# A change to a kernel

A Trainium2 kernel in raw Bass. Each change is traced through the code before it is run; then its result is given, and at the end why.

## The inputs

From the reference program:

~~~python
D_MODEL = 2048
BATCH = 1
SEQ = 256
DEPTH = 1
A_HEADS = 16
A_HEAD_DIM = 128
A_KV_RANK = 256
IDX_HEADS = 16
IDX_DIM = 64
TOPK_MAX = 256
Q_BLOCK = 128
M_HEADS = 8
M_QK_DIM = 128
M_V_DIM = 256
M_CHUNK = 64
N_GROUPS = 4
EXPERTS_PER_GROUP = 4
N_EXPERTS = N_GROUPS * EXPERTS_PER_GROUP
TOP_K_IN_GROUP = 2
EXPERT_FF = 512
PLE_DIM = 256
LN_EPS = 1e-5
DN_ALPHA = (2 * DEPTH) ** 0.25
DN_BETA = (8 * DEPTH) ** -0.25
_SPLITS = (
    ('a_q', A_HEADS * A_HEAD_DIM),
    ('a_ckv', A_KV_RANK),
    ('i_q', IDX_HEADS * IDX_DIM),
    ('i_k', IDX_DIM),
    ('i_w', IDX_HEADS),
    ('m_q', M_HEADS * M_QK_DIM),
    ('m_k', M_HEADS * M_QK_DIM),
    ('m_v', M_HEADS * M_V_DIM),
    ('m_o', M_HEADS * M_V_DIM),
    ('m_i', M_HEADS),
    ('m_f', M_HEADS),
    ('g_a', D_MODEL),
    ('g_m', D_MODEL),
)
IN_WIDTH = sum(n for _, n in _SPLITS)
kernel_name = 'hybrid_dsa_mlstm_hmoe_deepnorm'
F32 = jnp.float32
_drawn_inputs = setup_inputs
def setup_inputs(seed: int = 0) -> dict:
    key = jax.random.key(seed)
    ks = jax.random.split(key, 24)
    def w(k, shape, fan_in, scale=1.0):
        return jax.random.normal(k, shape, F32) * (scale * fan_in ** -0.5)
    def noise(k, shape, s):
        return jax.random.normal(k, shape, F32) * s
    return {
        'x': jax.random.normal(ks[0], (BATCH, SEQ, D_MODEL), F32),
        'p': jax.random.normal(ks[1], (DEPTH, BATCH, SEQ, PLE_DIM), F32),
        'w_in': w(ks[2], (DEPTH, D_MODEL, IN_WIDTH), D_MODEL),
        'kv_norm': 1.0 + noise(ks[3], (DEPTH, A_KV_RANK), 0.02),
        'w_ukv': w(ks[4], (DEPTH, A_KV_RANK, 2 * A_HEAD_DIM), A_KV_RANK),
        'm_i_bias': noise(ks[5], (DEPTH, M_HEADS), 0.1),
        'm_f_bias': 3.0 + noise(ks[6], (DEPTH, M_HEADS), 0.5),
        'w_proj_a': w(ks[7], (DEPTH, A_HEADS * A_HEAD_DIM, D_MODEL), A_HEADS * A_HEAD_DIM),
        'w_proj_m': w(ks[8], (DEPTH, M_HEADS * M_V_DIM, D_MODEL), M_HEADS * M_V_DIM),
        'w_out': w(ks[9], (DEPTH, D_MODEL, D_MODEL), D_MODEL, DN_BETA),
        'ln1_g': 1.0 + noise(ks[10], (DEPTH, D_MODEL), 0.02),
        'ln1_b': noise(ks[11], (DEPTH, D_MODEL), 0.02),
        'w_grp': w(ks[12], (DEPTH, D_MODEL, N_GROUPS), D_MODEL),
        'b_grp': noise(ks[13], (DEPTH, N_GROUPS), 0.01),
        'w_exp': w(ks[14], (DEPTH, D_MODEL, N_EXPERTS), D_MODEL),
        'b_exp': noise(ks[15], (DEPTH, N_EXPERTS), 0.01),
        'w_gate': w(ks[16], (DEPTH, N_EXPERTS, D_MODEL, EXPERT_FF), D_MODEL),
        'w_up': w(ks[17], (DEPTH, N_EXPERTS, D_MODEL, EXPERT_FF), D_MODEL),
        'w_down': w(ks[18], (DEPTH, N_EXPERTS, EXPERT_FF, D_MODEL), EXPERT_FF, DN_BETA),
        'w_ple': w(ks[19], (DEPTH, PLE_DIM, D_MODEL), PLE_DIM, DN_BETA),
        'w_ple_gate': w(ks[20], (DEPTH, D_MODEL, D_MODEL), D_MODEL),
        'ln2_g': 1.0 + noise(ks[21], (DEPTH, D_MODEL), 0.02),
        'ln2_b': noise(ks[22], (DEPTH, D_MODEL), 0.02),
    }
def setup_inputs(seed=0):
    import zlib
    import numpy as np
    out = dict(_drawn_inputs(seed))
    spreads = {}
    factors = {'kv_norm': 8.0,
     'b_grp': 26.759,
     'b_exp': 32.25,
     'ln2_g': 7.636,
     'ln2_b': 7.802,
     'm_i_bias': 3.492}
    for name, (base, spread) in spreads.items():
        noise = np.random.default_rng([zlib.crc32(name.encode()), seed]).standard_normal(out[name].shape)
        drawn = base * np.exp(spread * noise) if base else spread * noise
        out[name] = __import__('jax').numpy.asarray(drawn.astype(out[name].dtype))
    for name, factor in factors.items():
        out[name] = (out[name] * factor).astype(out[name].dtype)
    return out
~~~

## The kernel

This version passes the check below. Parts that the changes do not touch are left out, as marked.

~~~python
from contextlib import ExitStack
import concourse.bass as bass
from concourse import mybir
F32 = mybir.dt.float32
F32R = mybir.dt.float32r
I32 = mybir.dt.int32
ALU = mybir.AluOpType
ACT = mybir.ActivationFunctionType
AX = mybir.AxisListType.X
P = 128
NT = 2
TOK = NT * P
D = 2048
KT = D // P
NC = 512
HEADS, DH = 16, 128
RANK = 256
IH, ID = 16, 64
MH, MQ, MV = 8, 128, 256
GROUPS, EPG, FF = 4, 4, 512
NE = GROUPS * EPG
# ... lines 22 to 27 left out
C_Q, C_IDX, C_MQ, C_MV, C_MO, C_IF, C_GA = 0, 2048, 3408, 5456, 7504, 9552, 9568
# ... lines 29 to 31 left out
T_IDX, T_MQ, T_Q, T_MV, T_MO, T_MIX, T_OUT, T_END = 0, 3, 7, 11, 15, 19, 35, 39
CAP = P // 2
NP = NE // 2
CHUNKS = 4
UP_SLOTS, DOWN_SLOTS = 8, 4
RING, EARLY = 8, 1
TURN_BANKS = (4, 5, 0, 1)
# ... lines 39 to 47 stand in the diff
LOADS = []
for item in ORDER:
    for slot in range(SLOTS_OF[item[0]]):
        LOADS += [item + (slot, 0), item + (slot, 1)]
        if item + (slot,) in CHUNK_OF:
            LOADS.append(("ple", CHUNK_OF[item + (slot,)], 0, 0))
# ... lines 54 to 60 left out
G_X, G_MQ, G_Q, G_YM, G_MIX = 0, 8, 16, 24, 32
# ... lines 62 to 68 left out
    def __init__(self, eng, sem, base=0):
        self.eng, self.sem, self.base, self.n = eng, sem, base, 0
# ... lines 71 to 74 left out
def build(nc, x, p, w_in, kv_norm, w_ukv, m_i_bias, m_f_bias, w_proj_a, w_proj_m, w_out, ln1_g, ln1_b,
          w_grp, b_grp, w_exp, b_exp, w_gate, w_up, w_down, w_ple, w_ple_gate, ln2_g, ln2_b, out):
    with ExitStack() as ctx:
        ctx.enter_context(nc.allow_non_contiguous_dma(reason="narrow columns and broadcasts"))
        start = (nc.sbuf_base + 63) // 64 * 64
        def at(name, shape, offset, dt=F32):
            return nc.alloc_sbuf_tensor_at(name, [P] + shape, dt, offset=start + offset)
        def sem(name):
            return ctx.enter_context(nc.semaphore(name))
        W32 = at("w_ring", [4, 4, NC], 0)
# ... lines 85 to 88 left out
        Z4 = Z3 + 33024
        ZC = Z4 + 8192
        ZS = ZC + 4096
        xTh = at("xT_hi", [KT, TOK], Z0, F32R)
        xTl = at("xT_lo", [KT, TOK], Z0 + 16384, F32R)
        EW = at("ple_early", [EARLY, D], Z0 + 16384)
# ... lines 95 to 120 left out
        wukv = at("wukv", [2, 2 * DH], Z2 + 25216)
        kvg = at("kv_norm_rows", [RANK], Z2 + 27264)
# ... lines 123 to 132 left out
        XS = at("x_rows", [NT, D], Z3)
# ... lines 134 to 139 left out
        xg = at("xg", [KT, EPG * CAP], Z3)
        SC = at("idx_scores", [NT, TOK], Z4)
        MK = at("key_mask", [NT, TOK], Z4 + 2048)
        kT = at("kT", [TOK], Z4 + 4096)
        V = at("v", [NT, DH], Z4 + 5120)
        DI = at("distance", [NT, TOK], Z4 + 6144)
        ex = at("mlstm_exp", [384], Z4 + 3072)
        wt = at("mlstm_wT", [384], Z4 + 4608)
# ... lines 148 to 154 stand in the diff
        ident = at("ident", [P], ZC)
        identR = at("ident_r", [P], ZC + 512, F32R)
# ... lines 157 to 160 left out
        small = at("small", [768], ZS)
# ... lines 162 to 168 left out
        ift, bif, ut, en = tiny(32), tiny(16), tiny(16), tiny(16)
        dn, rdn = tiny(2), tiny(2)
        bnst, mv2 = tiny(48), tiny(4)
        brt, lgt, rp = tiny(20), tiny(40), tiny(32)
# ... lines 173 to 176 left out
        cg, flagf, tslg = tiny(4), tiny(1), tiny(2 * EPG)
        lgc, lbc, fold = tiny(KT), tiny(KT), tiny(32)
        flag = at("flag", [2], ZS + 3072, I32)
        B = [ctx.enter_context(nc.psum_tensor(f"bank{i}", [P, NC], F32)) for i in range(8)]
        slot_taken = sem("slot_taken")
        landed = [sem(f"w_landed{q}") for q in range(4)]
        hi_ready, lo_ready, slot_free = sem("hi_ready"), sem("lo_ready"), sem("slot_free")
        bank_free = [sem("bank_free0"), sem("bank_free1")]
        tp_ready, tp_hi = sem("tp_ready"), sem("tp_hi")
# ... lines 186 to 191 stand in the diff
        rms_ss, rms_r, kvn_ready = sem("rms_sumsq"), sem("rms_rstd"), sem("kvn_ready")
        kv_T, kv_Tc, kv_mm, kv_c = sem("kv_T"), sem("kv_T_copied"), sem("kv_mm"), sem("kv_copied")
# ... lines 194 to 203 left out
        combined, g_act, g_dve = sem("combined"), sem("gathered_act"), sem("gathered_dve")
# ... lines 205 to 209 left out
        h1_hi, h1_lo, res_gain, res_ready = sem("h1_hi"), sem("h1_lo"), sem("res_gain"), sem("res_ready")
        nmr_ready = sem("nmr_ready")
        ple_in, pT_mm, pT_c, pp_mm, pp_c = sem("ple_in"), sem("pT_mm"), sem("pT_copied"), sem("pp_mm"), sem("pp_copied")
        ple_sig, ple_done, ple_ev = sem("ple_sig"), sem("ple_done"), sem("ple_evac")
        early_in, early_used = [sem(f"early_in{s}") for s in range(EARLY)], sem("early_used")
# ... lines 215 to 217 left out
        sel_ready, selT_mm, selT_c = sem("sel_ready"), sem("selT_mm"), sem("selT_copied")
        g_mm = sem("g_mm")
        e_sig, e_gate, e_hid, e_T, e_Tc = sem("e_sig"), sem("e_gate"), sem("e_hid"), sem("e_T"), sem("e_T_copied")
        y_hi, y_lo, y_mm, y_add = sem("y_hi"), sem("y_lo"), sem("y_mm"), sem("y_add")
# ... lines 222 to 227 left out
        def cols_of(w, c0, width=NC):
            v = w.rearrange("(t p) n -> p t n", p=P)
            return lambda q: v[:, 4 * q:4 * q + 4, bass.ds(c0, width)]
        block = ctx.enter_context(nc.Block())
        @block.sync
        def _(sp):
            def load_tile(t, chunk, width=NC):
                for q in range(4):
                    sp.wait_ge(lo_ready, HALVES * t + 2 * q + 2)
                    sp.sem_inc(slot_taken, 1)
                    sp.dma_start(W32[:, q, :, 0:width], chunk(q)).then_inc(landed[q], 16)
# ... lines 239 to 249 stand in the diff
            load_tiles(T_MV, 8, w_in[0], C_MV)
            with sp.Fori(0, 4) as i:
                load_tile(T_MIX + 4 * i, cols_of(w_in[0], C_GA + NC * i))
                load_tile(T_MIX + 4 * i + 1, cols_of(w_proj_a[0], NC * i))
                load_tile(T_MIX + 4 * i + 2, cols_of(w_in[0], C_GM + NC * i))
                load_tile(T_MIX + 4 * i + 3, cols_of(w_proj_m[0], NC * i))
            load_tiles(T_OUT, 2, w_out[0], 0)
            ple_v = w_ple_gate[0].rearrange("(p t) n -> p t n", p=P)
            sp.wait_ge(slot_free, SLOT_CREDIT + HALVES * (T_MIX + 15))
# ... lines 259 to 270 left out
            def ring_load(m, dst, src):
                if m < 4:
                    sp.wait_ge(lo_ready, HALVES * T_END + 2 * m + 2)
                elif m < RING:
                    sp.wait_ge(slot_free, SLOT_CREDIT + HALVES * T_END)
                else:
                    sp.wait_ge(ring_used, m - RING + 1)
                sp.dma_start(dst, src).then_inc(ring_in[m % RING], 16)
# ... lines 279 to 316 left out
        def _(pl):
# ... lines 318 to 333 left out
            pl.wait_ge(rms_ss, 1)
            g.tensor_tensor(rstd, rstd, mhalf, ALU.pow).then_inc(rms_r, 1)
            pl.wait_ge(sc_used, 2 * IH)
# ... lines 337 to 340 left out
            pl.wait_ge(topk_done, 1)
# ... lines 342 to 345 left out
            pl.wait_ge(tp_free[0], G_YM // 2)
            pl.wait_ge(tp_free[1], G_YM // 2)
            for u in range(8):
                a, h0, q = u // 4, 4 * (u % 4), 4 * (u % 2)
                w = P * (a + 1)
                if u >= 2:
                    pl.wait_ge(pt_T, probs_turned(u - 1))
# ... lines 353 to 356 left out
                g.tensor_tensor(LG[:, q:q + 4, 0:w], LG[:, q:q + 4, 0:w],
                                MK[:, a, 0:w].unsqueeze(1).to_broadcast([P, 4, w]), ALU.add).then_inc(lg_bias, 1)
            def deviation(n):
                pl.wait_ge(var_ready, n)
                g.tensor_tensor(rstd, rstd, mhalf, ALU.pow).then_inc(rstd_ready, 1)
# ... lines 362 to 368 stand in the diff
        @block.tensor
        def _(pe):
            mm = nc.tensor.matmul
            def half(t, h, lh, ll, banks, ks, width, start, stop):
                s = h % 4
                pe.wait_ge(hi_ready, HALVES * t + h + 1)
                for kk, k in enumerate(ks):
                    for m, b in enumerate(banks):
# ... lines 377 to 383 left out
            def dense(tb, oh, ol, width=NC, i=0, step=2, after=None):
                s = tb % 2
                pe.wait_ge(bank_free[s], tb // 2 + (step // 2) * i + 1)
                banks = [B[2 * s][:, 0:width], B[2 * s + 1][:, 0:width]]
# ... lines 388 to 392 left out
            def turn(g0, src, r, banks=2):
                a, k4 = r // 4, r % 4
                if g0 + r >= banks:
                    pe.wait_ge(tp_free[r % 2], (g0 + r - banks) // 2 + 1)
                for k in range(4):
                    c = (4 * k4 + k) * P
                    last = nc.tensor.transpose(B[4 + r % banks][:, k * P:k * P + P], src[:, a, c:c + P], ident[:])
                last.then_inc(tp_ready, 1)
            def turned(g0):
                pe.wait_ge(tp_free[0], g0 // 2)
                pe.wait_ge(tp_free[1], g0 // 2)
            pe.sem_inc(slot_free, SLOT_CREDIT)
# ... lines 405 to 415 stand in the diff
                if n == 0:
                    pe.wait_ge(idx_evac, 3)
# ... lines 418 to 457 left out
            def after(h):
                if h == 0:
                    idx_turn(4)
                    latent_turn()
                if h == 2:
                    keys_values()
                if h >= 4:
                    score_pair(h - 4)
# ... lines 466 to 469 left out
            def after(h):
                if h == 0:
                    pe.wait_ge(bank_free[0], (T_Q - 1) // 2 + 2)
                    pe.wait_ge(sc_relu, 16)
                turn(G_MQ, tokm, h)
            dense(T_Q + 1, xTh, xTl, after=after)
            def after(h):
# ... lines 477 to 484 left out
            def after(h):
# ... lines 486 to 494 left out
            def after(h):
                if h == 0:
                    pe.wait_ge(bank_free[0], (T_MV - 1) // 2 + 2)
                turn(G_Q, tokq, h)
# ... lines 499 to 531 left out
            def attend(b):
                def after(h):
                    if h < 2:
                        logits(2 * b + h)
                    if h in (4, 5):
                        probs_turn(2 * b + h - 4)
                    if h in (5, 6):
                        values(2 * b + h - 5)
# ... lines 540 to 562 left out
            def recurrent(first):
                def after(h):
                    n = first + h
                    if n >= 3 and (n - 3) % 2 == 0 and (n - 3) // 2 < MH:
                        head_values((n - 3) // 2)
                    if n >= 0 and n % 2 == 0 and n // 2 < MH:
                        head_scores(n // 2)
# ... lines 570 to 574 left out
            def after(h):
                if h == 0:
                    pe.wait_ge(ml_out, MH)
                if h < 7:
                    turn(G_YM, YM, h)
                if h == 6:
                    turn(G_YM, YM, 7)
# ... lines 582 to 592 left out
            order = (0, 4, 1, 5, 2, 6, 3, 7)
# ... lines 594 to 604 left out
            def after(h):
                if h in (3, 4):
                    mix_turn(h + 3)
                if h == 5:
                    turned(G_MIX + 8)
# ... lines 610 to 613 left out
            def after(h):
# ... lines 615 to 679 left out
            def ple_rows(w, b, q, first, last, ts=range(4)):
                for t in ts:
                    k = 4 * q + t
                    for a in range(NT):
                        ins = mm(B[b + a][:, :], hT[:, k, a * P:a * P + P], w[:, t * NC:t * NC + NC],
                                 start=first and t == 0, stop=last and t == 3)
                return ins
            def ple_chunk(at, b):
                i = CHUNK_OF[at]
                pe.wait_ge(ple_ev, i + 1)
                ple_rows(landed_load(("ple", i, 0, 0)), b, (i + EARLY) % 4, True, True).then_inc(ring_used, 1)
            def row_table(bank, s):
                for pair in range(2):
                    for a in range(NT):
                        c = pair * TOK + a * P
                        last = mm(B[bank][:, c:c + P], selg[:, a, pair * P:pair * P + P], identR[:], start=True, stop=True)
                last.then_inc(s, 1)
            def weight_table(bank, s):
                for pair in range(2):
                    for a in range(NT):
                        last = mm(B[bank][:, 4 * pair:4 * pair + 4], selg[:, a, pair * P:pair * P + P].bitcast(F32),
                                  combw[:, 4 * a:4 * a + 4], start=a == 0, stop=a == 1)
                last.then_inc(s, 1)
            def gather_pair(i, b):
                for kk in range(2):
                    for part, src in enumerate((h1h, h1l)):
                        for a in range(NT):
                            last = mm(b[:, kk * TOK:kk * TOK + TOK], src[:, a, 2 * i + kk, :], selg[:, a, :],
                                      start=part == 0 and a == 0, stop=part == 1 and a == 1)
                return last
            def gather(g):
                pe.wait_ge(sel_ready, g + 1)
                row_table(0, selT_mm)
                weight_table(1, selT_mm)
                for i in range(8):
                    if i < 2:
                        pe.wait_ge(selT_c, 2 * g + i + 1)
                    elif i % 2:
                        pe.wait_ge(g_dve, 4 * (g - 1) + i // 2)
# ... lines 719 to 736 stand in the diff
                    for e in range(2):
                        last = mm(B[b0 + i % 2][CAP * e:CAP * e + CAP, :], xg[:, k, (e0 + e) * CAP:(e0 + e) * CAP + CAP],
                                  w[e][:, t * NC:t * NC + NC], start=k == 0, stop=k == KT - 1)
# ... lines 740 to 756 stand in the diff
                        if n >= 2:
                            scatter(n - 2, 0, 4)
                            scatter(n - 2, 1, 6)
# ... lines 760 to 765 stand in the diff
            def hidden_turn(bank, s):
                for k in range(4):
                    last = nc.tensor.transpose(B[bank][:, k * P:k * P + P], hid[:, k * P:k * P + P], ident[:])
# ... lines 769 to 778 left out
            def down(n):
                pe.wait_ge(e_Tc, n + 1)
                if n:
                    pe.wait_ge(y_add, 2 * CHUNKS * n)
                for k in range(DOWN_SLOTS):
                    w = landed_pair("down", n, k)
                    down_slot(w, k, hidT[:, n % 2]).then_inc(ring_used, 2)
                    if k == 1:
                        if n == NP - 2:
                            turn_pair(n + 1)
                        if n % 2 == 0 and n < NP - 2:
                            pe.wait_ge(ple_ev, max(chunks_in("up", n + 1)) + 2)
# ... lines 791 to 811 left out
                    mm(B[b0 + a][:, :], s, ygl[:, c, :], start=False, stop=True).then_inc(y_mm, 1)
            expert_counts()
# ... lines 814 to 821 stand in the diff
                else:
                    down(n)
            pe.wait_ge(e_Tc, NP)
            pe.wait_ge(ple_ev, len(CHUNKS_IN) + 1)
# ... lines 826 to 839 left out
            with pe.If(over > 0):
                pe.wait_ge(y_add, 2 * CHUNKS * NP)
                for r in range(3):
                    with pe.Fori(0, GROUPS) as g:
# ... lines 844 to 848 left out
                        for i in range(8):
                            if i >= 2:
                                pe.wait_ge(o_gc, 8 * j + i - 1)
                            gather_pair(i, B[2 + i % 2]).then_inc(o_gm, 1)
# ... lines 853 to 877 left out
        def _(ac):
            link = Link(ac, act)
            fn = nc.scalar.activation
            def split(t, h0=0, h1=HALVES, width=NC, before=None):
# ... lines 882 to 888 stand in the diff
                        fn(WH[:, h % 4, :, width:width + 16], wif[:, 2 * h:2 * h + 2, :], ACT.Copy)
                    fn(WH[:, h % 4, :, 0:width], W32[:, h // 2, 2 * (h % 2):2 * (h % 2) + 2, 0:width],
                       ACT.Copy).then_inc(hi_ready, 1)
            def product(t):
                ac.wait_ge(slot_free, SLOT_CREDIT + HALVES * (t + 1))
            def four(b):
                return B[b][:, :].rearrange("p (k n) -> p k n", k=4)
            def turned(g0, dst, r, parts, bank=None, banks=2):
                a, k4 = r // 4, r % 4
# ... lines 898 to 922 stand in the diff
                a, r = n // 2, n % 2
                ac.wait_ge(idx_T, n + 1)
                if n < 4:
                    fn(iqT[:, 4 * r:4 * r + 4, a * P:a * P + P], four(4 + r), ACT.Copy).then_inc(idx_Tc, 1)
                else:
                    fn(ikT[:], B[6][:, 0:TOK], ACT.Copy).then_inc(idx_Tc, 1)
# ... lines 929 to 937 left out
            def before(h):
                if h < 4:
                    idx_copy(h)
                if h == 4:
                    idx_copy(4)
                    ac.wait_ge(kv_T, 1)
                    fn(kvT[:], B[7][:, :].rearrange("p (k n) -> p k n", k=2), ACT.Copy).then_inc(kv_Tc, 1)
                if h == 6:
                    ac.wait_ge(kv_mm, 1)
                    fn(kT[:], B[6][:, 0:TOK], ACT.Copy).then_inc(kv_c, 1)
                    fn(V[:], B[7][:, 0:TOK].rearrange("p (a n) -> p a n", a=2), ACT.Copy).then_inc(kv_c, 1)
# ... lines 949 to 1010 left out
                def before(h):
                    n = first + h
                    if n >= 4 and n % 2 == 0 and (n - 4) // 2 < MH:
                        head_exp((n - 4) // 2)
                    if h == 3:
                        o_gate(j)
                    if first < 0:
                        attend(4)(h)
# ... lines 1019 to 1032 left out
            order = (0, 4, 1, 5, 2, 6, 3, 7)
            def mix_turned(n):
                turned(G_MIX, lambda k, a: mixTh[:, k:k + 4, a * P:a * P + P], order[n], True, n)
            def before(h):
                if h == 0:
                    ac.wait_ge(ml_out, MH)
                if h == 3:
                    gate_sig(0, 0)
            split(T_MIX + 1, before=before)
            split(T_MIX + 2, before=lambda h: ym_turned(h - 4) if h >= 4 else None)
            def before(h):
                if h < 3:
                    ym_turned(h + 4)
                if h == 2:
                    ym_turned(7)
                if h == 3:
                    gate_sig(0, 1)
# ... lines 1050 to 1054 left out
                def before(h):
                    if h == 3:
                        gate_sig(i, 1)
                    if i == 3 and h >= 5:
                        mix_turned(h - 5)
# ... lines 1060 to 1074 left out
            def before(h):
                if h == 0:
                    mix_turned(7)
                if h == 1:
                    ac.wait_ge(mix_ready, 4)
                    ac.dma_start(pin[:], p[0, 0].rearrange("(a p) k -> p a k", p=P)).then_inc(ple_in, 16)
            split(T_OUT + 1, before=before)
            split(T_OUT + 2)
            def before(h):
                if h == 4:
                    ac.wait_ge(pT_mm, 1)
                    fn(pT[:], B[6][:, :].rearrange("p (k n) -> p k n", k=2), ACT.Copy).then_inc(pT_c, 1)
# ... lines 1087 to 1115 left out
            def ple_gate(j):
                ac.wait_ge(ple_ev, 4 * j + 4 - EARLY + 1)
                fn(psg[:], psg[:], ACT.Sigmoid).then_inc(ple_sig, 1)
# ... lines 1119 to 1127 left out
            def row_table(ready, r0, bank, s, dst):
                ac.wait_ge(ready, r0 + 1)
                fn(selT[:, dst, :, :], B[bank][:, :].rearrange("p (n t) -> p n t", n=2), ACT.Copy).then_inc(s, 1)
            def weight_table(ready, r0, bank, s, weights):
                ac.wait_ge(ready, r0 + 2)
                for e in range(2):
                    last = fn(weights[CAP * e:CAP * e + CAP, :], B[bank][CAP * e:CAP * e + CAP, e:e + 12:6], ACT.Copy)
                last.then_inc(s, 1)
# ... lines 1136 to 1141 left out
            def gained(i, b):
                for k in (2 * i, 2 * i + 1):
                    last = fn(xg[:, k, :], b[:, k % 2 * TOK:k % 2 * TOK + TOK], ACT.Identity, bias=lbc[:, k:k + 1],
                              scale=lgc[:, k:k + 1])
                return last
            def gathered(g):
                used("up", 2 * g - 1, UP_SLOTS - 1)
                for i in range(0, 8, 2):
                    ac.wait_ge(g_mm, 8 * g + i + 1)
                    gained(i, B[0]).then_inc(g_act, 1)
            def sig(n):
# ... lines 1153 to 1155 left out
                fn(sgm[:], B[2 * (n % 2)][:, :], ACT.Sigmoid).then_inc(e_sig, 1)
            def hidden_turned(n):
                ac.wait_ge(e_T, n + 1)
                if n >= 2:
                    used("down", n - 2, DOWN_SLOTS - 1)
                fn(hidT[:, n % 2, :, :], four(turn_bank(n)), ACT.Copy).then_inc(e_Tc, 1)
            def y_part(n, c):
                used("down", n, c if n == NP - 1 else DOWN_SLOTS - 1)
# ... lines 1164 to 1178 stand in the diff
            ac.wait_ge(r_all, 1)
            over = ac.value_load(flag[0:1, 0:1], min_val=0, max_val=1)
            for kind, n in ORDER:
                if kind == "up":
                    if n:
                        hidden_turned(n - 1)
# ... lines 1185 to 1190 stand in the diff
                        hidden_turned(n + 1)
# ... lines 1192 to 1200 stand in the diff
                    for c in range(CHUNKS):
                        y_part(n, c)
            with ac.If(over > 0):
                ac.wait_ge(y_mm, 2 * CHUNKS * NP)
                for r in range(3):
                    with ac.Fori(0, GROUPS) as g:
# ... lines 1207 to 1209 left out
                        for i in range(8):
                            ac.wait_ge(o_gm, 8 * j + i + 1)
                            gained(i, B[2 + i % 2]).then_inc(o_gc, 1)
                        for pair in range(2):
                            m0 = N_LOADS + PAIR_LOADS * (pair + 2 * GROUPS * r)
                            ac.wait_ge(ring_used, m0 + 2 * UP_SLOTS + 2 * PAIR_LOADS * g)
                            fn(sgm[:], B[0][:, :], ACT.Sigmoid).then_inc(o_sig, 1)
                            ac.wait_ge(o_T, 2 * j + pair + 1)
                            fn(hidT[:, 0, :, :], four(2), ACT.Copy).then_inc(o_Tc, 1)
                            ac.wait_ge(ring_used, m0 + PAIR_LOADS + 2 * PAIR_LOADS * g)
                            for c in range(CHUNKS):
                                fn(ygh[:, c, :], B[4 + c][:, :], ACT.Copy).then_inc(o_yh, 1)
            ac.wait_ge(nmr_ready, 1)
            for k in range(PARTS):
                a, c = k // 4, slice(k % 4 * NC, k % 4 * NC + NC)
                fn(RES[:, a, c], RES[:, a, c], ACT.Identity, bias=nmr[:, a:a + 1], scale=rstd[:, a:a + 1]).then_inc(nrm_a, 1)
        @block.vector
        def _(dv):
# ... lines 1228 to 1230 left out
            def split(t, h0=0, h1=HALVES, width=NC, before=None):
                for h in range(h0, h1):
# ... lines 1233 to 1238 left out
                    v.tensor_tensor(WL[:, h % 4, :, 0:width], W32[:, h // 2, 2 * (h % 2):2 * (h % 2) + 2, 0:width],
                                    WH[:, h % 4, :, 0:width].bitcast(F32), ALU.subtract).then_inc(lo_ready, 1)
            def product(t):
                dv.wait_ge(slot_free, SLOT_CREDIT + HALVES * (t + 1))
            def four(b):
                return B[b][:, :].rearrange("p (k n) -> p k n", k=4)
            def turned(h0, hi, lo, r, n, banks=2):
                a, k4 = r // 4, r % 4
                dv.wait_ge(tp_hi, h0 + n + 1)
                s = (slice(None), slice(4 * k4, 4 * k4 + 4), slice(a * P, a * P + P))
                v.tensor_tensor(lo[s], four(4 + n % banks), hi[s].bitcast(F32), ALU.subtract).then_inc(tp_free[n % 2], 1)
# ... lines 1250 to 1256 left out
                    last = v.tensor_copy(dst(a), src)
                last.then_inc(bank_free[t % 2], 1)
# ... lines 1259 to 1270 stand in the diff
                if h == 3:
                    product(T_IDX + 2)
                    dv.wait_ge(small_in, 96)
                    for a in range(NT):
                        ins = v.tensor_tensor(ift[:, 16 * a:16 * a + 16], B[a][:, LAST_W:LAST_W + 16], bif, ALU.add)
# ... lines 1276 to 1283 left out
                if h == 4:
# ... lines 1285 to 1288 left out
                    v.tensor_scalar(rstd, rstd, 1.0 / RANK, EPS, ALU.mult, ALU.add).then_inc(rms_ss, 1)
                    v.tensor_copy(identR[:], ident[:]).then_inc(identr_ready, 1)
# ... lines 1291 to 1309 left out
            def before(h):
                if h == 3:
                    mq_rows(0)
            split(T_MQ + 1, before=before)
            def before(h):
                if h == 3:
                    mq_rows(1)
                score_sum(h)
            split(T_MQ + 2, before=before)
            def before(h):
                if h == 3:
                    mq_rows(2)
                score_sum(8 + h)
# ... lines 1323 to 1336 left out
            def before(h):
                if h == 3:
                    mq_rows(3)
                if h >= 2:
                    best(h - 2)
# ... lines 1342 to 1344 left out
            def before(h):
                if h == 3:
                    q_rows(0)
                best(6 + h)
            split(T_Q + 1, before=before)
            R = [rows[0:MH, r, :] for r in range(13)]
            def before(h):
                if h < 2:
                    best(14 + h)
                if h == 2:
                    chosen()
                if h == 3:
                    q_rows(1)
# ... lines 1358 to 1379 left out
            def before(h):
                if h == 2:
                    dv.wait_ge(row_T, 1)
                    link(v.tensor_copy(ut, B[6][:, 0:16]))
                    v.tensor_copy(en, B[6][:, 16:32]).then_inc(row_Tc, 1)
                if h == 3:
                    q_rows(3)
# ... lines 1387 to 1389 left out
            def before(h):
                if h == 3:
                    link(v.memset(mv[:, :, :, MV:MV + 1], 1.0))
                    mv_rows(0)
# ... lines 1394 to 1485 left out
            def before(h):
                n = 22 + h
                if n - 7 < 16 and n % 2 == 1:
                    head_out((n - 7) // 2)
            split(T_MIX + 1, before=before)
            def before(h):
                if h == 3:
                    mix_part(0, 0)
                if h >= 4:
                    turned(8, ymTh, ymTl, h - 4, h - 4)
            split(T_MIX + 2, before=before)
            def before(h):
                if h < 3:
                    turned(8, ymTh, ymTl, h + 4, h + 4)
                if h == 2:
                    turned(8, ymTh, ymTl, 7, 7)
            split(T_MIX + 3, before=before)
            order = (0, 4, 1, 5, 2, 6, 3, 7)
# ... lines 1504 to 1522 left out
            def before(h):
                if h < 3:
                    mix_turned(h + 3)
                if h == 3:
                    mix_part(3, 1)
                if h == 7:
                    mix_turned(6)
            split(T_OUT, before=before)
            def before(h):
                if h == 0:
                    mix_turned(7)
                if h == 3:
                    res_part(0)
# ... lines 1536 to 1658 left out
            def ple_part(j):
# ... lines 1660 to 1722 left out
            dv.wait_ge(r_all, 1)
            over = dv.value_load(flag[0:1, 0:1], min_val=0, max_val=1)
            for kind, n in ORDER[:-1]:
                for slot in range(SLOTS_OF[kind]):
                    if kind == "up" and n >= 2 and slot in (2, 5):
                        for c in (0, 1) if slot == 2 else (2, 3):
                            add(n - 2, c, 4 + 2 * (c % 2))
# ... lines 1730 to 1742 stand in the diff
                    for c in range(CHUNKS):
                        y_part(n, c)
# ... lines 1745 to 1764 left out
            with dv.If(over > 0):
                link2 = Link(dv, dve_over)
                for r in range(3):
                    link2(v.tensor_scalar(iota[:], iota[:], float(CAP), None, ALU.add))
                    with dv.Fori(0, GROUPS) as g:
                        j = GROUPS * r + g
                        for a in range(NT):
                            v.tensor_copy(tslg[:, EPG * a:EPG * a + EPG], tslot[:, bass.ds(NE * a + EPG * g, EPG)]).then_inc(o_tsl, 1)
# ... lines 1773 to 1803 left out
            def gained(k):
                r, c = part(k)
                dv.wait_ge(nrm_a, k + 1)
                v.tensor_tensor(r, r, ln2g[:, c], ALU.mult).then_inc(nrm_g, 1)
# ... lines 1808 to 1836 left out
~~~

## The check

Each version is built for the chip and then run in the instruction-level simulator with its race detector on. The run must end, and the outputs must be finite and agree with the reference within bounds. A version can fail by a data race, a semaphore race, a deadlock, NaN or inf, wrong values, a read of memory that it has not written, or a refusal by the build. The simulator fills memory that was never written with NaN and refuses most reads of bytes that still belong to an earlier tile.

## Change 1, to the kernel above

~~~diff
--- before.py
+++ after.py
@@ -39,9 +39,9 @@
 ORDER = (("up", 0), ("up", 1)) + sum(((("down", n), ("up", n + 2)) for n in range(NP - 2)), ()) + (("down", NP - 2),
                                                                                               ("down", NP - 1))
 SLOTS_OF = {"up": UP_SLOTS, "down": DOWN_SLOTS}
-CHUNKS_IN = (("up", 0, 1), ("up", 0, 3), ("up", 0, 5), ("up", 1, 2), ("up", 1, 5), ("up", 2, 5), ("down", 1, 1),
-             ("up", 3, 5), ("up", 4, 5), ("down", 3, 1), ("up", 5, 5), ("up", 6, 5), ("down", 5, 1), ("up", 7, 5),
-             ("down", 6, 1))
+CHUNKS_IN = (("up", 1, 2), ("up", 1, 4), ("up", 2, 2), ("up", 2, 5), ("down", 1, 1), ("up", 3, 2), ("up", 3, 5),
+             ("up", 4, 2), ("up", 4, 5), ("down", 3, 1), ("up", 5, 2), ("up", 5, 5), ("up", 6, 5), ("down", 5, 1),
+             ("up", 7, 5))
 CHUNK_OF = {at: i for i, at in enumerate(CHUNKS_IN)}
 def chunks_in(kind, n):
     return [i for i, at in enumerate(CHUNKS_IN) if at[:2] == (kind, n)]
@@ -148,7 +148,7 @@
         sg = at("gate_sig", [2, NT, NC], Z4)
         pT = at("pT", [2, TOK], Z4)
         pin = at("p_rows", [NT, PLE], Z4 + 2048)
-        iota = at("iota", [CAP], Z4)
+        iota = at("iota", [CAP], ZS + 3136)
         wr = at("w_router", [KT, 32], Z4 + 2048)
         rrow = at("router_rows", [TOK], Z4 + 4096)
         psg = at("ple_sig", [NT, NC], Z4 + 4096)
@@ -186,6 +186,7 @@
         tp_free = [sem("tp_free0"), sem("tp_free1")]
         ident_ready, const_ready, identr_ready = sem("ident_ready"), sem("const_ready"), sem("identr_ready")
         x_in, small_in = [sem(f"x_in{n}") for n in range(4)], sem("small_in")
+        first_in = sem("first_half_in")
         dve, dve_over, act, pool = sem("dve_link"), sem("dve_link_overflow"), sem("act_link"), sem("pool_link")
         idx_evac = sem("idx_evac")
         idx_T, idx_Tc = sem("idx_T"), sem("idx_T_copied")
@@ -239,11 +240,21 @@
             def load_tiles(t0, n, w, c0):
                 with sp.Fori(0, n) as i:
                     load_tile(t0 + i, cols_of(w, c0 + NC * i))
-            for n in range(4):
-                a, c = n // 2, slice(n % 2 * D // 2, (n % 2 + 1) * D // 2)
-                sp.dma_start(XS[:, a, c], x[0, a * P:a * P + P, c]).then_inc(x_in[n], 16)
-            for j in range(2):
-                load_tile(T_IDX + j, cols_of(w_in[0], C_IDX + NC * j))
+            def first_rows(k0, n):
+                return w_in[0].rearrange("(t p) n -> p t n", p=P)[:, k0:k0 + n, C_IDX:C_IDX + NC]
+            def x_columns(q):
+                c = slice(q * NC, q * NC + NC)
+                sp.dma_start(XS[:, :, c], x[0].rearrange("(a p) k -> p a k", p=P)[:, :, c]).then_inc(x_in[q], 16)
+            sp.dma_start(W32[:, 0, 0:2, :], first_rows(0, 2)).then_inc(first_in, 16)
+            x_columns(0)
+            sp.dma_start(W32[:, 0, 2:4, :], first_rows(2, 2)).then_inc(landed[0], 16)
+            x_columns(1)
+            for q in range(1, 4):
+                sp.dma_start(W32[:, q, :, :], first_rows(4 * q, 4)).then_inc(landed[q], 16)
+                if q < 3:
+                    x_columns(q + 1)
+            sp.sem_inc(slot_taken, 4)
+            load_tile(T_IDX + 1, cols_of(w_in[0], C_IDX + NC))
             load_tile(T_IDX + 2, cols_of(w_in[0], C_IDX + 2 * NC, LAST_W), LAST_W)
             load_tiles(T_MQ, 4, w_in[0], C_MQ)
             load_tiles(T_Q, 4, w_in[0], C_Q)
@@ -362,7 +373,6 @@
             pl.wait_ge(pT_mm, 1)
             g.memset(wr[:], 0.0).then_inc(wr_zero, 1)
             deviation(1)
-            pl.wait_ge(pp_mm, 8)
             g.iota(iota[:], pattern=[[1, CAP]], base=0, channel_multiplier=0,
                    allow_small_or_imprecise_dtypes=True).then_inc(iota_ready, 1)
             deviation(2)
@@ -405,11 +415,29 @@
             pe.sem_inc(bank_free[0], 1)
             pe.sem_inc(bank_free[1], 1)
             pe.wait_ge(ident_ready, 1)
-            for r in range(8):
-                pe.wait_ge(x_in[r // 2], 16)
-                turn(G_X, XS, r, 4)
-            turned(G_MQ)
-            dense(T_IDX, xTh, xTl)
+            def x_turn(q):
+                pe.wait_ge(x_in[q], 16)
+                for a in range(NT):
+                    n = 2 * q + a
+                    if n >= 4:
+                        pe.wait_ge(tp_free[a], q - 1)
+                    for k in range(4):
+                        c = (4 * q + k) * P
+                        last = nc.tensor.transpose(B[4 + n % 4][:, k * P:k * P + P], XS[:, a, c:c + P], ident[:])
+                    last.then_inc(tp_ready, 1)
+            def x_turned(q):
+                pe.wait_ge(tp_free[0], q + 1)
+                pe.wait_ge(tp_free[1], q + 1)
+            def after(h):
+                if h in (0, 1, 3):
+                    x_turn((0, 1, 3).index(h) + 1)
+                if h % 2 and h < 6:
+                    x_turned((h + 1) // 2)
+            for n in range(24):
+                nc.tensor.transpose(B[7][:, 0:P], ident[:], ident[:])
+            x_turn(0)
+            x_turned(0)
+            dense(T_IDX, xTh, xTl, after=after)
             dense(T_IDX + 1, xTh, xTl)
             dense(T_IDX + 2, xTh, xTl, LAST_W + 16)
             def idx_turn(n):
@@ -719,18 +747,14 @@
                     else:
                         pe.wait_ge(g_act, 8 + 4 * (g - 1) + i // 2)
                     gather_pair(i, B[i % 2]).then_inc(g_mm, 1)
-            def first_gather():
-                pe.wait_ge(sel_ready, 1)
-                row_table(4, selT_mm)
-                pe.wait_ge(h1_hi, NT)
-                for i in range(8):
-                    if i % 2 == 0:
-                        pe.wait_ge(h1_lo, i // 2 + 1)
+            def first_pairs(q):
+                if q == 0:
+                    pe.wait_ge(pp_c, 8)
+                pe.wait_ge(h1_lo, q + 1)
+                for i in (2 * q, 2 * q + 1):
                     if i >= 2:
                         pe.wait_ge(g_act, i - 1)
-                    gather_pair(i, B[i % 2]).then_inc(g_mm, 1)
-                pe.wait_ge(combined, 1)
-                weight_table(5, selT_mm)
+                    gather_pair(i, B[6 + i % 2]).then_inc(g_mm, 1)
             def up_slot(w, i, b0, e0):
                 for t in range(4):
                     k = 4 * (i // 2) + t
@@ -740,17 +764,23 @@
                 return last
             def up(n):
                 b, other = 2 * (n % 2), 2 * ((n + 1) % 2)
-                if n % 2 == 0:
+                if n and n % 2 == 0:
                     pe.wait_ge(g_act, 8 + 4 * (n // 2))
-                    if n:
-                        pe.wait_ge(g_dve, 4 * (n // 2))
+                    pe.wait_ge(g_dve, 4 * (n // 2))
                 if n:
-                    pe.wait_ge(ple_ev, max(chunks_in("up", n - 1) + chunks_in("down", n - 2)) + 2)
+                    pe.wait_ge(ple_ev, max(chunks_in("up", n - 1) + chunks_in("down", n - 2), default=-1) + 2)
                 for i in range(UP_SLOTS):
                     w = landed_pair("up", n, i)
+                    if n == 0 and i % 2 == 0:
+                        pe.wait_ge(g_act, i + 2)
                     up_slot(w, i, b, 2 * (n % 2)).then_inc(ring_used, 2)
-                    if (n, i) == (0, 0):
-                        ple_rows(EW[:, 0, :], 2, 0, True, True, (2, 3)).then_inc(early_used, 1)
+                    if n == 0 and i in (1, 3):
+                        if i == 1:
+                            pe.wait_ge(combined, 1)
+                            weight_table(5, selT_mm)
+                        first_pairs(i // 2 + 2)
+                    if n == 0 and i == 6:
+                        ple_rows(EW[:, 0, :], 2, 0, True, True, (1, 2, 3)).then_inc(early_used, 1)
                     if i == 2:
                         if n:
                             turn_pair(n - 1)
@@ -760,6 +790,8 @@
                     if i == 5 and n >= 2:
                         scatter(n - 2, 2, 4)
                         scatter(n - 2, 3, 6)
+                        pe.wait_ge(e_Tc, n)
+                    if i == 2 and n >= 2 and ("up", n, i) in CHUNK_OF:
                         pe.wait_ge(e_Tc, n)
                     if ("up", n, i) in CHUNK_OF:
                         ple_chunk(("up", n, i), other)
@@ -814,8 +846,12 @@
             ple_product(7)
             pe.wait_ge(bank_free[1], 20)
             pe.wait_ge(early_in[0], 16)
-            ple_rows(EW[:, 0, :], 2, 0, True, True, (0, 1))
-            first_gather()
+            ple_rows(EW[:, 0, :], 2, 0, True, True, (0,))
+            pe.wait_ge(sel_ready, 1)
+            row_table(4, selT_mm)
+            pe.wait_ge(h1_hi, NT)
+            first_pairs(0)
+            first_pairs(1)
             for kind, n in ORDER[:-1]:
                 if kind == "up":
                     up(n)
@@ -882,7 +918,9 @@
                 for h in range(h0, h1):
                     if before:
                         before(h)
-                    if h % 2 == 0:
+                    if t == T_IDX and h == 0:
+                        ac.wait_ge(first_in, 16)
+                    elif h % 2 == 0 or t == T_IDX and h == 1:
                         ac.wait_ge(landed[h // 2], 16 * (t + 1))
                     ac.wait_ge(slot_free, HALVES * t + h + 1)
                     if width == LAST_W:
@@ -898,25 +936,32 @@
                 n = r if bank is None else bank
                 ac.wait_ge(tp_ready, g0 + n + 1)
                 fn(dst(4 * k4, a), four(4 + n % banks), ACT.Copy).then_inc(tp_hi if parts else tp_free[n % 2], 1)
-            for r in range(8):
-                turned(G_X, lambda k, a: xTh[:, k:k + 4, a * P:a * P + P], r, True, banks=4)
+            def x_turned(q):
+                for a in range(NT):
+                    n = 2 * q + a
+                    ac.wait_ge(tp_ready, G_X + n + 1)
+                    fn(xTh[:, 4 * q:4 * q + 4, a * P:a * P + P], four(4 + n % 4), ACT.Copy).then_inc(tp_hi, 1)
             def before(h):
                 if h == 1:
+                    x_turned(0)
+                if h and h % 2 == 0:
+                    x_turned(h // 2)
+            split(T_IDX, before=before)
+            def before(h):
+                if h == 0:
+                    ac.dma_start(bif[:, 0:8], m_i_bias[0:1, :].to_broadcast([P, MH])).then_inc(small_in, 16)
+                if h == 1:
+                    ac.dma_start(bif[:, 8:16], m_f_bias[0:1, :].to_broadcast([P, MH])).then_inc(small_in, 16)
+                if h == 2:
+                    ac.dma_start(wukv[:], w_ukv[0].rearrange("(k p) n -> p k n", p=P)).then_inc(small_in, 16)
+                if h == 3:
+                    ac.dma_start(kvg[:], kv_norm[0:1, :].to_broadcast([P, RANK])).then_inc(small_in, 16)
+                if h == 4:
+                    ac.dma_start(brt[:, 0:4], b_grp[0:1, :].to_broadcast([P, 4])).then_inc(small_in, 16)
+                if h == 5:
+                    ac.dma_start(brt[:, 4:20], b_exp[0:1, :].to_broadcast([P, NE])).then_inc(small_in, 16)
                     ac.dma_start(wif[:], w_in[0].rearrange("(t p) n -> p t n", p=P)[:, :, C_IF:C_IF + 16]).then_inc(if_in, 16)
-                if h == 2:
-                    ac.dma_start(bif[:, 0:8], m_i_bias[0:1, :].to_broadcast([P, MH])).then_inc(small_in, 16)
-                if h == 3:
-                    ac.dma_start(bif[:, 8:16], m_f_bias[0:1, :].to_broadcast([P, MH])).then_inc(small_in, 16)
-                if h == 4:
-                    ac.dma_start(wukv[:], w_ukv[0].rearrange("(k p) n -> p k n", p=P)).then_inc(small_in, 16)
-                if h == 5:
-                    ac.dma_start(kvg[:], kv_norm[0:1, :].to_broadcast([P, RANK])).then_inc(small_in, 16)
-                if h == 6:
-                    ac.dma_start(brt[:, 0:4], b_grp[0:1, :].to_broadcast([P, 4])).then_inc(small_in, 16)
-                if h == 7:
-                    ac.dma_start(brt[:, 4:20], b_exp[0:1, :].to_broadcast([P, NE])).then_inc(small_in, 16)
-            split(T_IDX, before=before)
-            split(T_IDX + 1)
+            split(T_IDX + 1, before=before)
             ac.wait_ge(if_in, 16)
             split(T_IDX + 2, width=LAST_W)
             def idx_copy(n):
@@ -1164,15 +1209,16 @@
                 if n:
                     ac.wait_ge(y_mm, 2 * SCATTER_AT[n - 1, c] + 2)
                 fn(ygh[:, c, :], B[c if n == NP - 1 else 4 + c][:, :], ACT.Copy).then_inc(y_hi, 1)
-            row_table(selT_mm, 0, 4, selT_c, 0)
             ac.wait_ge(r_one, 1)
             fn(r2[:, 0:8], gd, ACT.Exp).then_inc(r_exp, 1)
             ac.wait_ge(r_log, 1)
             fn(r2[:, 8:16], ed, ACT.Exp).then_inc(r_exp, 1)
+            row_table(selT_mm, 0, 4, selT_c, 0)
             for i in range(8):
+                if i == 4:
+                    weight_table(selT_mm, 0, 5, selT_c, cg[:, 0:2])
                 ac.wait_ge(g_mm, i + 1)
-                gained(i, B[i % 2]).then_inc(g_act, 1)
-            weight_table(selT_mm, 0, 5, selT_c, cg[:, 0:2])
+                gained(i, B[6 + i % 2]).then_inc(g_act, 1)
             fn(lng[:], lng[:], ACT.Copy, scale=ALPHA).then_inc(rows_scaled, 1)
             fn(lnb[:], lnb[:], ACT.Copy, scale=ALPHA).then_inc(rows_scaled, 1)
             ple_started(0, 2)
@@ -1185,6 +1231,8 @@
                     for i in chunks_in(kind, n):
                         if (i + EARLY) % 4 == 0:
                             ple_started((i + EARLY) // 4, 2 * ((n + 1) % 2))
+                        if (i + EARLY) % 4 == 3:
+                            ple_gate((i + EARLY) // 4)
                     sig(n)
                 else:
                     if n == NP - 2:
@@ -1192,9 +1240,6 @@
                     if n % 2 == 0 and n < NP - 2:
                         group_tables(n // 2 + 1)
                         gathered(n // 2 + 1)
-                for i in chunks_in(kind, n):
-                    if (i + EARLY) % 4 == 3:
-                        ple_gate((i + EARLY) // 4)
                 if kind == "down":
                     if n == 0:
                         ac.wait_ge(res_ready, NT)
@@ -1259,12 +1304,21 @@
             def at_three(f, *args):
                 return lambda h: f(*args) if h == 3 else None
             dv.sem_inc(lo_ready, RING_CREDIT)
-            for r in range(8):
-                turned(0, xTh, xTl, r, r, 4)
+            def x_turned(q):
+                for a in range(NT):
+                    n = 2 * q + a
+                    dv.wait_ge(tp_hi, n + 1)
+                    s = (slice(None), slice(4 * q, 4 * q + 4), slice(a * P, a * P + P))
+                    v.tensor_tensor(xTl[s], four(4 + n % 4), xTh[s].bitcast(F32), ALU.subtract).then_inc(tp_free[a], 1)
+            def before(h):
+                if h == 1:
+                    x_turned(0)
+                if h and h % 2 == 0:
+                    x_turned(h // 2)
             def idx_rows(j):
                 w = min(NC, IDX_W - NC * j)
                 evac(T_IDX + j, lambda a: P1[:, a, NC * j:NC * j + w])
-            split(T_IDX)
+            split(T_IDX, before=before)
             split(T_IDX + 1, before=at_three(idx_rows, 0))
             split(T_IDX + 2, width=LAST_W, before=at_three(idx_rows, 1))
             def before(h):
@@ -1730,13 +1784,12 @@
                     i = CHUNK_OF.get((kind, n, slot), -EARLY)
                     if (i + EARLY) % 4:
                         ple_added(i, 2 * ((n + (kind == "up")) % 2))
+                    if (i + EARLY) % 4 == 3:
+                        ple_part((i + EARLY) // 4)
                 if kind == "up":
                     hidden(n)
                     if n % 2 == 0 and n < NP - 2:
                         select(n // 2 + 1)
-                for i in chunks_in(kind, n):
-                    if (i + EARLY) % 4 == 3:
-                        ple_part((i + EARLY) // 4)
                 if kind == "down":
                     if n % 2 == 0 and n < NP - 2:
                         gathered(n // 2 + 1)
~~~

### Trace

1. Hunks, in order.
 - `CHUNKS_IN`: still 15 entries, new places.
 - `iota`: from Z4 to ZS+3136.
 - New semaphore `first_in`.
 - SP: x loaded by column quarter, and tile 0 weights interleaved with it.
 - Pool: `wait_ge(pp_mm, 8)` before `g.iota` removed.
 - PE start: 24 transposes into B[7], then x transposes inside `dense(T_IDX)`, banks 4-7.
 - PE `first_pairs`: gather in B[6], B[7] instead of B[0], B[1].
 - PE `up`: early PLE rows, weight table and pairs 4-7 moved inside; new waits.
 - PE: rows (0,), row table, pairs 0-3 before the loop.
 - ACT: split waits, `x_turned`, small DMAs moved to tile 1, first gather reordered, `ple_gate` before `sig`.
 - DVE: `x_turned`, and `ple_part` inside the slot loop.

2. `iota`. `small` takes ZS..ZS+3072 (768*4) and `flag` ends at 3080. `iota` takes 3136..3392 and meets neither. The old wait guarded Z4 bytes shared with `pT`; the new bytes share nothing printed. Readers still have `iota_ready`. Growth is about 300 bytes.

3. Tile 0 loads. ACT half 0 reads `W32[:, 0, 0:2]` after `first_in` 16. Half 1 reads `W32[:, 0, 2:4]` after `landed[0]` 16, through `t == T_IDX and h == 1`. Halves 2, 4, 6 wait `landed[1..3]` 16. Can the next tile's `landed[0]` increment meet the first wait? `load_tile(T_IDX + 1)` first waits `lo_ready` 8+0+2 = 10; with a credit of 8 (matching the old free first tile) that is halves 0 and 1 subtracted, after ACT's wait. No. `slot_taken` still gains 4 for tile 0; no SP wait stands before the increment.

4. x transposes. `x_columns(q)` fills columns 512q..512q+511 of both row halves; `x_turn(q)` waits `x_in[q]` 16 and reads (4q+k)*128, the same columns. Banks:
 - q=0: B4, B5.
 - q=1: B6, B7.
 - q=2: B4, B5 after `tp_free[a]` 1, so DVE has read n=0,1.
 - q=3: B6, B7 after `tp_free[a]` 2, so n=2,3 are read.
 DVE's read follows ACT's through `tp_hi`, so both readers are covered. The warm-up transposes write B7 with no reader and precede n=3 on the same queue; `ident_ready` is already waited.

5. Does the interleaving deadlock? ACT: half 0, x_turned(0), half 1, x_turned(1), halves 2-3, x_turned(2), halves 4-5, x_turned(3). PE waits q=0 before half 0; ACT and DVE supply it after splitting half 0, which the slot credit allows. After half 0 PE writes q=1, after half 1 it writes q=2 and waits `tp_free` 2, after half 3 it writes q=3 and waits 3, after half 5 it waits 4. Half h uses k=2h, 2h+1: half 2 needs k=4 (q=1 ready), half 4 needs k=8 (q=2), half 6 needs k=12 (q=3). ACT's half 4 needs `slot_free` 5, supplied by PE half 0. It closes. At the end `tp_free` is 4 and 4, what the old `turned(G_MQ)` = 8//2 demanded.

6. Small DMAs. Six still add 16 to `small_in`, and the reader waits 96. `wif` is issued at h=5 of tile 1 and `if_in` waited right after that split.

7. First gather on B6, B7. The previous contents there are guarded by `pp_c` 8; its increments are left out, but eight products 0..7 and the old `pp_mm` 8 agree with that count. `first_pairs(q)` does pairs 2q and 2q+1 after `h1_lo` q+1, as before. Pair i waits `g_act` i-1, so bank 6+i%2 has been read of pair i-2.

8. Is `xg` read too early in `up(0)`? `up_slot` i reads k=4(i//2)..+3; `gained(j)` writes k=2j, 2j+1. Slots 0,1 need 2 gains, and the wait is i+2 = 2. Slot 2: 4; slot 4: 6; slot 6: 8. Exact. Banks 0, 1 no longer hold the first gather. Their last users, tile 38 and the h1 turns, precede `sel_ready` by data dependence.

9. Order against ACT. PE after slot 1: `combined` 1, weight table in B5, pairs 4 and 5 (`g_act` 3, 4). ACT does gains 0-3, then at i==4 the weight table wait (`selT_mm` 2), then gains 4-7. PE slot 1 needs only 2 gains. `combined` needs the two Exp results, and ACT now issues these before `row_table`, so no cycle appears. The DVE code for `r_one`, `r_log` and `combined` is left out.

10. Early PLE rows. `ple_rows(..., (0,))` has start at t==0; `(1, 2, 3)` has start False and stop at t==3, in B2, B3. Between them PE writes B4, B5, B6, B7, B0, B1. The Trainium skill's PSUM page says a starting matmul clears the flags of its own bank only, so the partial sum survives. `early_used` comes after slot 6; ACT reaches `ple_started(0, 2)` after gain 7, which slot 6 waits for. No loop. An SP wait on `early_used`, if any, is left out.

11. Chunk order. i: 0,1 up1; 2,3 up2; 4 down1; 5,6 up3; 7,8 up4; 9 down3; 10,11 up5; 12 up6; 13 down5; 14 up7. This follows `ORDER`. With `EARLY` 1, remainder 3 falls on i=2, 6, 10, 14 and remainder 0 on 3, 7, 11, all "up". So dropping the gate from ACT's down branch loses nothing. The total is 16, matching `len(CHUNKS_IN) + 1`.

12. Bank waits. `up(1)` waits `default=-1` + 2 = 1: early rows evacuated from B2, B3. `up(2)`: 3. `up(3)`: 6. `up(5)`: 11. `up(7)`: 15. The gathers in down 0, 2, 4 wait 3, 8, 13, with no empty `max`. A chunk at slot 2 lands in banks pair n-1 used; `turn_pair(n - 1)` precedes it, and for n>=2 `e_Tc` n is waited. For n=1 that wait is absent; `turn_bank(0)` is left out, yet ("up", 1, 2) was already a chunk with the same wait structure, now one with the ordering `ple_ev` 1. Nothing printed puts turn 0 in B0 or B1.

13. Gate before `sig`. In `up(2)`: PE slot 2 turns, scatters, waits `e_Tc` 2 (ACT's `hidden_turned(1)` is first in its branch), and issues chunk 2. DVE adds it (`ple_ev` 4) and enters `ple_part(0)`; ACT `ple_gate(0)` waits 0+4-1+1 = 4, then signals. Chunk 3 waits `ple_ev` 4, ACT's `ple_started(1)` follows. In `up(7)` gate 3 waits 16, given by chunk 14. DVE's slot-2 and slot-5 adds need scatters PE issues before the chunk. No cycle. Had the gate stayed behind `sig(2)`, ACT would meet chunk 3's start before gate 0; the new place avoids that.

14. Weighing. No certain fault is found. The riskiest new access is `up_slot` reading `xg` during the first gather, closed by `pe.wait_ge(g_act, i + 2)`. Remaining doubt sits in left-out lines: `early_used` waiters, `pp_c`, the first turn bank. The forecast is a pass.

Verdict before the run: it passes the check (chance of passing: 78 in 100).

### Result

The version failed with a data race.

~~~text
RaceCondition: Single-core race (core 0)
READ(res_100) without proper synchronization with prior op WRITE(res_100) which is DVE instruction #828, but this READ is only synchronized with DVE instructions through #827.
Prior Instruction I-13345 : DVE TensorTensor wait:S[dve_link]>=140 out=[dt.float32@res_100_set+1024:[[4096, 128], [2048, 2], [1, 512]]] in=[dt.float32@res_100_set+1024:[[4096, 128], [2048, 2], [1, 512]], dt.float32@ple_sig_115_set:[[1024, 128], [1, 1024]]] op=AluOpType.add  update:S[ple_done]++1
Current Instruction I-13348 : DVE TensorTensor wait:S[y_add]>=21 out=[dt.float32@res_100_set+1024:[[4096, 128], [1, 512]]] in=[dt.float32@res_100_set+1024:[[4096, 128], [1, 512]], dt.float32@bank4_set:[[512, 128], [1, 512]]] op=AluOpType.add  update:S[y_add]++1
~~~

## Trying a fix

The message pairs two DVE instructions. The prior one, I-13345, adds `ple_sig` into columns 1024 to 1535 of both row halves of `res` and raises `ple_done`; the current one, I-13348, adds bank 4 into those columns of the first half after `y_add` 21. Offset 1024 is column part 2, so the writer is `ple_part(2)`, due at chunk 10, now `("up", 5, 2)`. The reader is likely `add(3, 2, 4)` in slot 5 of `up(5)`: 21 fits 8*2+5, the preceding pair's add there. Moving `ple_part` from behind `hidden(n)` into the slot loop put the write directly before these adds. Queue order does not make the sum visible. The repair can wait for the part's own `ple_done` before a later add; placing this after `ple_part` covers all four parts and keeps the new order. Parts 0, 1 and 3 have no same-column add left in their branch.

~~~diff
--- before.py
+++ after.py
@@ -1787,4 +1787,5 @@
                     if (i + EARLY) % 4 == 3:
                         ple_part((i + EARLY) // 4)
+                        dv.wait_ge(ple_done, (i + EARLY) // 4 + 1)
                 if kind == "up":
                     hidden(n)
~~~

Part 2 is followed by a wait for `ple_done` 3, which counts the increment on I-13345, so the sum is written before the slot-5 adds read it. Every increment it counts comes from DVE instructions already issued, so no cycle can arise if each part raises `ple_done` once, as the message suggests; `ple_part` itself is left out. The remaining risk is a second fault hidden in `up(6)`, `up(7)` or the tail, where the moved chunks and gates have not been run. Chance of passing: 82 in 100.

The patched version passed the check.

The run confirms that a wait on `ple_done` after `ple_part` ends the race; it was not made on a chip. The patch cures the fault. Only part 2 is followed by an add to its block in the same branch, so the reported pair does not need the waits after parts 0, 1 and 3. The cause omits that chunk 10's move from `("up", 5, 5)` matters too. That each part raises `ple_done` once rests on left-out lines; the passing run agrees with it.

## Why change 1 failed

A wait covers no DVE instruction issued after those whose increments it counts, and two instructions on one DVE queue are not ordered for data by their place in it. Before the change, chunk 10 came at slot 5 and its part ran after `hidden(n)`, so the DVE's work of down 4 and the slot-2 adds of up 6 came before the block's next add; waits there likely covered the write.

The Trainium skill's VectorE page says DRAIN does not protect a same-engine read-after-write, and its example reads stale tail columns. Here the first read takes half 0, while the write's tail is in half 1. Harm on the chip is therefore not settled, and not run.

The trace in hindsight. Step 13 went wrong. It followed the moved call ("DVE adds it (`ple_ev` 4) and enters `ple_part(0)`") only as a deadlock question and closed with "No cycle". It traced parts 0 and 3, and never asked which `res` columns `ple_part(2)` leaves for the next `add`.

Step 11 already listed 10 at up5, and the kernel listing, just above the changed hunk, printed `slot in (2, 5)` with `(0, 1) if slot == 2 else (2, 3)`. With the new entry `("up", 5, 2)` of `CHUNKS_IN`, these put part 2 at slot 2 of up 5 and the add of column block 2 at slot 5, three slots later.

Step 14 then ranked the `xg` reads as riskiest and named no same-engine reuse of `RES`. The patched version leaves those reads as they were and passes.

To carry over. When a read-modify-write of an accumulator moves nearer to another one on the same VectorE queue, compute which columns each touches. Then find the semaphore wait that covers the latest writer, because an older writer's count does not.
